# A change to a kernel

A Trainium2 kernel in Tile. Each change is traced through the code before it is run; then its result is given, and at the end why.

## The inputs

From the reference program:

~~~python
D_MODEL = 1024
BATCH = 1
SEQ = 256
DEPTH = 1
N_MEM = 256
D_FF = 2816
NORM_EPS = 1e-6
NEG_INF = -1e30
FORCE_SCORE = 1e4
NSA_HEADS = 8
NSA_GROUPS = 2
NSA_HPG = NSA_HEADS // NSA_GROUPS
NSA_HEAD_DIM = 64
CMP_BLOCK = 32
CMP_STRIDE = 16
CMP_HIDDEN = 256
SEL_BLOCK = 64
SEL_TOPK = 16
WINDOW = 512
WIN_QBLOCK = 128
SEL_QCHUNK = 16
REL_BUCKETS = 32
REL_MAX_DIST = 128
DN_HEADS = 4
DN_HEAD_DIM = 128
DN_CONV = 4
DN_CHUNK = 64
X_HEADS = 4
X_HEAD_DIM = 128
N_BRANCH = 3
NSA_Q = NSA_HEADS * NSA_HEAD_DIM
NSA_KV = NSA_GROUPS * NSA_HEAD_DIM
DN_W = DN_HEADS * DN_HEAD_DIM
X_W = X_HEADS * X_HEAD_DIM
IN_SPLITS = (NSA_Q, 6 * NSA_KV, 3 * NSA_HEADS, 3 * DN_W, DN_HEADS, DN_HEADS, DN_W, X_W)
IN_WIDTH = NSA_Q + 6 * NSA_KV + 3 * NSA_HEADS + 3 * DN_W + 2 * DN_HEADS + DN_W + X_W
DEPTH_2 = 2
D_CONV = D_MODEL // 2
D_POOL = D_MODEL // 2
CONV_K = 31
POOL_WINDOWS = (2, 4, 8, 16)
N_POOL_GROUPS = len(POOL_WINDOWS)
POOL_GROUP = D_POOL // N_POOL_GROUPS
N_BRANCHES = 2
def setup_inputs(seed=0):
    out = dict(first_inputs(seed))
    for name, value in second_inputs(seed + 1).items():
        if name != "x":
            out[name + "_2"] = value
    return out
def setup_inputs(seed=0):
    import zlib
    import numpy as np
    out = dict(_drawn_inputs(seed))
    spreads = {}
    factors = {'ffn1_pre_norm': 2.872,
     'ffn1_post_norm': 4.124,
     'cmp_pos_k': 8.0,
     'dn_out_norm': 3.703,
     'mem_norm': 8.0,
     'mix_post_norm': 4.019,
     'ffn2_pre_norm': 4.852,
     'ffn2_post_norm': 6.469,
     'mixer_norm_g_2': 5.493,
     'b_ada_2': 3.068,
     'conv_b_2': 8.0,
     'conv_ln_g_2': 8.0,
     'conv_ln_b_2': 8.0,
     'b_conv_out_2': 8.0,
     'pool_scale_2': 3.626,
     'ffn_norm_g_2': 3.329,
     'b_router_group_2': 8.0,
     'b_router_expert_2': 8.0}
    for name, (base, spread) in spreads.items():
        noise = np.random.default_rng([zlib.crc32(name.encode()), seed]).standard_normal(out[name].shape)
        drawn = base * np.exp(spread * noise) if base else spread * noise
        out[name] = jnp.asarray(drawn.astype(out[name].dtype))
    for name, factor in factors.items():
        out[name] = (out[name] * factor).astype(out[name].dtype)
    return out
~~~

## The kernel

This version passes the check below. Parts that the changes do not touch are left out, as marked.

~~~python
import numpy as np
from contextlib import ExitStack
import concourse.bass as bass
import concourse.bacc as bacc
import concourse.tile as tile
from concourse import mybir
from concourse.bass_utils import run_bass_kernel_spmd
F32 = mybir.dt.float32
F32R = mybir.dt.float32r
AF = mybir.ActivationFunctionType
ALU = mybir.AluOpType
AX = mybir.AxisListType
PSUM = bass.MemoryType.PSUM
T = 256
KD = 8
# ... lines 16 to 30 left out
class Packer:
    def __init__(self):
        self.parts = []
        self.off = {}
        self.width = 0
# ... lines 36 to 40 left out
        self.off[name] = (self.width, arr.shape[1])
# ... lines 42 to 44 left out
        return np.ascontiguousarray(np.concatenate(self.parts, 1).astype(np.float32, copy=False))
def pack_ffn(w_gate, w_up, w_down):
    wg = np.asarray(w_gate)
    both = np.concatenate([wg, np.asarray(w_up)], 1)
    nh = wg.shape[1] // 128
# ... lines 50 to 63 left out
    same = (i[:, None] // 64) == (i[None, :] // 64)
# ... lines 65 to 88 left out
W_IN_DN = 1304
def pack(inp):
    I = {n: np.asarray(v) for n, v in inp.items()}
    g = {n: Packer() for n in ("base", "mix", "l2")}
    base, mix = g["base"], g["mix"]
# ... lines 94 to 105 left out
    dn = W_IN_DN
# ... lines 107 to 119 left out
    wp = w[:, cols]
    d["win"] = blocks(wp, order_nk(KD, wp.shape[1] // 128))
    tk = np.concatenate([np.arange(512 + 3 * 128, 512 + 4 * 128), np.arange(512 + 5 * 128, 512 + 6 * 128),
# ... lines 123 to 129 left out
    for n in ("nsa", "dn", "mem"):
        wb = I["w_branch_" + n][0]
        if n == "nsa":
            perm = np.concatenate([np.concatenate([np.arange(c * 64, c * 64 + 64), np.arange((4 + c) * 64, (4 + c) * 64 + 64)]) for c in range(4)])
            wb = wb[perm]
# ... lines 135 to 163 left out
    for l in range(2):
# ... lines 165 to 180 left out
        d[f"ppw{l}"] = np.ascontiguousarray(pw.reshape(128, 1024))
# ... lines 182 to 184 left out
        d[f"edn{l}"] = np.ascontiguousarray(q("w_expert_down").reshape(32, 2, 128, 1024).transpose(0, 2, 1, 3).reshape(32, 128, 2048))
# ... lines 186 to 193 stand in the diff
        self.cp = es.enter_context(tc.tile_pool(name="const", bufs=1))
        self.ring = es.enter_context(tc.tile_pool(name="ring", bufs=ring))
# ... lines 196 to 201 stand in the diff
        self.load_consts("base", self.cp)
        zf = self.ring.tile([128, 2048], F32, name="zf", tag="raw")[:, 0:512]
        nc.vector.memset(zf, 0.0)
        self.zr = self.cp.tile([128, 512], F32R, name="zr")
        nc.vector.tensor_copy(self.zr, zf)
    def load_consts(self, grp, pool):
        w = sum(x[1] for x in self.off[grp].values())
        t = pool.tile([128, w], F32, name="c_" + grp, bufs=1)
# ... lines 210 to 219 stand in the diff
    S = C
    def load(self, ap, w=2048):
        pools = self.rings
        self.turn = (self.turn + 1) % sum(b for _, b in pools)
        i = self.turn
        for pool, b in pools:
            if i < b:
                break
            i -= b
# ... lines 229 to 254 stand in the diff
        nc.vector.tensor_tensor(lo, src, hi.bitcast(F32), ALU.subtract)
    def rsq(self, ss_ps, n, name):
        nc = self.nc
        s = self.t1([128, T], name + "s")
        r = self.wk.tile([128, T], F32, name=name, tag="rr", bufs=1)
        nc.scalar.activation(s, ss_ps, AF.Sqrt, bias=self.C("eps"), scale=1.0 / n)
        nc.vector.reciprocal(r, s)
        return r
    def sumsq(self, chunks, name):
        nc = self.nc
        ss = self.psw([128, T], name=name)
        n = len(chunks)
        for k, c in enumerate(chunks):
            sq = self.t1([128, T], "sq")
            nc.scalar.activation(sq, c, AF.Square)
            nc.tensor.matmul(ss, lhsT=self.C("ones"), rhs=sq, start=k == 0, stop=k == n - 1)
        return ss
    def normed(self, x, gain, name):
        nc = self.nc
        r = self.rsq(self.sumsq([x[:, k, :] for k in range(KD)], name + "ss"), 1024, name + "r")
        uh = self.b1.tile([128, KD, T], F32R, name="uh", tag="uh")
        ul = self.b1.tile([128, KD, T], F32R, name="ul", tag="ul")
        for k in range(KD):
            u = self.t1([128, T], "u")
# ... lines 279 to 305 stand in the diff
        NH = a[name + "_gu"].shape[0]
        self.zero_banks(acc)
        def down(jj, acts):
            w = self.wslot(a[name + "_dn"][jj])
            for n in range(KD):
                for i in range(2):
                    j = 2 * jj + i
                    out = acc[n // 2][:, n % 2, :]
                    self.mm3(out, w, i * KD + n, acts[i], 0, False, j == NH - 1 and n % 2 == 1)
        pend = None
        acts = []
        for j in range(NH):
            w = self.wslot(a[name + "_gu"][j])
            g = self.psw([128, 2, T], name="gu")
            for half in range(2):
                for k in range(KD):
                    self.mm3(g[:, half, :], w, half * KD + k, u, k, k == 0, k == KD - 1)
            sg = self.t1([128, T], "sg")
            nc.scalar.activation(sg, g[:, 0, :], AF.Silu)
            ac = self.t1([128, T], "ac")
            nc.vector.tensor_tensor(ac, sg, g[:, 1, :], ALU.mult)
            ah = self.wk.tile([128, 1, T], F32R, name="ah", tag="ah", bufs=5)
# ... lines 328 to 379 stand in the diff
        return self.wk.tile(shape, dt, name=name, tag="t2", bufs=self.n2)
    def t1(self, shape, name, dt=F32):
        return self.wk.tile(shape, dt, name=name, tag="t1", bufs=self.n1)
    def tr(self, out, in_, ident=None):
        n = in_.shape[0]
# ... lines 385 to 393 stand in the diff
        u = self.normed(x, "mix_pre_norm", "mp")
        uh, ul = u
# ... lines 396 to 417 stand in the diff
        sg = small([128, 2, 28], "sgate")
# ... lines 419 to 421 left out
        nc.vector.tensor_tensor(z, gab[:, :, 24:28], C("dtb").unsqueeze(1).to_broadcast([128, 2, 4]), ALU.add)
# ... lines 423 to 447 left out
        def wchunk(ci, name):
            sl = ci // 2
# ... lines 450 to 456 left out
        for ci in range(12):
# ... lines 458 to 486 left out
        for tt in range(2):
# ... lines 488 to 501 left out
        for tt in range(2):
# ... lines 503 to 510 left out
        for tt in range(2):
            tk = slice(tt * 128, tt * 128 + 128)
            pk = self.pc([128, 4, 128], "pk")
# ... lines 514 to 518 left out
            pv = self.pc([128, 4, 128], "pv")
# ... lines 520 to 559 left out
        for s in (2, 4, 8, 16, 32):
            for tt in range(2):
# ... lines 562 to 566 left out
                pt = self.pc([128, 4, 128], "pt")
# ... lines 568 to 576 left out
        for tt in range(2):
# ... lines 578 to 631 left out
        dnh, dnl = self.t4([128, 4, T], "dnh", F32R), self.t4([128, 4, T], "dnl", F32R)
# ... lines 633 to 635 left out
        for h2 in range(2):
            rb = self.pc([128, 2, T], "rbo")
            for j in range(2):
                h = h2 * 2 + j
                nc.tensor.matmul(rb[:, j, :], lhsT=C("ident")[0:4, h:h + 1].to_broadcast([4, 128]), rhs=ro, start=True, stop=True)
# ... lines 641 to 665 stand in the diff
                    pr_ = slice(par * 64, par * 64 + 64)
                    for hf in range(2):
                        src = ps[pr_, hf * 16:hf * 16 + 240].rearrange("p (c j r) -> p j c r", c=15, j=8, r=2)[:, :, :, par]
# ... lines 669 to 675 stand in the diff
            tt_ = self.t1([30, 256], "cth")
# ... lines 677 to 712 stand in the diff
                                 rhs=kcz.rearrange("p a b -> p (a b)"), start=True, stop=True)
        for tt in range(2):
            nb = (7, 15)[tt]
            o0 = (159, 31)[tt]
            lg = Pc[:, tt, :, :, 0:nb]
# ... lines 718 to 721 left out
            nc.vector.tensor_tensor(lg, lg, mx.unsqueeze(3).to_broadcast([128, 4, 2, nb]), ALU.subtract)
# ... lines 723 to 726 left out
            nc.vector.tensor_tensor(sm, sm, sg[:, tt, 0:8].rearrange("p (a c) -> p c a", a=2), ALU.mult)
# ... lines 728 to 742 stand in the diff
                    for g in range(2):
                        nc.vector.tensor_tensor(Pv[0][:, :, g, :], pl[0][:, :, g, :],
                                                Tb[g][:, c:c + 1, 128:256].to_broadcast([128, 2, 128]), ALU.add)
# ... lines 746 to 752 stand in the diff
                        Pg.append([P2[b_][:, g, :] for g in range(2)])
# ... lines 754 to 760 left out
                for b_, g in grp:
                    nc.scalar.activation(Pg[b_][g], Pg[b_][g], AF.Exp, bias=mx[:, b_, g:g + 1], accum_out=sm[:, b_, g:g + 1])
                nc.vector.reciprocal(sm, sm)
                nc.vector.tensor_tensor(sm, sm, sg[:, tt, 8:24].rearrange("p (b a c) -> p b a c", b=2, a=2)[:, :, :, c], ALU.mult)
                for b_, g in grp:
                    nc.gpsimd.tensor_scalar(Pg[b_][g], Pg[b_][g], sm[:, b_, g:g + 1], None, ALU.mult)
                nkt = tt + 1
# ... lines 768 to 855 stand in the diff
            h_, l_ = mgh[ci // 4][:, ci % 4, :], mgl[ci // 4][:, ci % 4, :]
            nc.scalar.mul(h_, mg[ci], 0.5)
            nc.vector.scalar_tensor_tensor(l_, mg[ci], 0.5, h_.bitcast(F32), ALU.mult, ALU.subtract)
# ... lines 859 to 895 stand in the diff
        sh = C(f"mod{l}")[:, which * 24:which * 24 + 8]
        for k in range(KD):
            u = self.t1([128, T], "u")
            nc.vector.scalar_tensor_tensor(u, x[:, k, :], C(f"modA{l}", which * 8 + k), r, ALU.mult, ALU.mult)
# ... lines 900 to 907 stand in the diff
        ul = wk.tile([128, KD, T], F32R, name="ul", tag="ul", bufs=1)
        for k, z, sh in self.modnorm(x, l, 0):
            nc.scalar.activation(uh[:, k, :], z, AF.Identity, bias=sh)
            nc.vector.scalar_tensor_tensor(ul[:, k, :], z, sh, uh[:, k, :].bitcast(F32), ALU.add, ALU.subtract)
        u = (uh, ul)
        slots = {}
        def chunk(ci, name):
            if ci // 2 not in slots:
                slots[ci // 2] = self.wslot(a[f"pin{l}"][ci // 2])
            ps = self.psw([128, T], name)
            self.dense(slots[ci // 2], (ci % 2) * KD, u, ps)
            return ps
# ... lines 920 to 925 stand in the diff
            nc.scalar.activation(t, pg, AF.Tanh, scale=0.5)
# ... lines 927 to 935 stand in the diff
            ps = chunk(8 + g, "pool")
            up = wk.tile([128, 16 + T], F32, name="up", tag="up", bufs=3)
            nc.gpsimd.memset(up[:, 0:16], 0.0)
            nc.scalar.copy(up[:, 16:], ps)
# ... lines 940 to 945 left out
            m = self.t1([128, T], "pm")
            nc.gpsimd.tensor_tensor(m[:, 0:16], s[:, 16:32], C("icount")[:, g * 16:g * 16 + 16], ALU.mult)
# ... lines 948 to 960 stand in the diff
            y = self.t1([128, T], "yb")
            nc.scalar.activation(y, ps, AF.Copy, scale=C(f"pool_scale{l}", ci))
            g = gt[8 + ci]
            nc.vector.scalar_tensor_tensor(g, g, 1.0, y, ALU.add, ALU.mult)
        ps = self.psw([128, T], "mu")
# ... lines 966 to 976 left out
        mh = wk.tile([128, KD, T], F32R, name="mh", tag="uh", bufs=1)
        ml = wk.tile([128, KD, T], F32R, name="ml", tag="ul", bufs=1)
        for sl in range(2):
            w = self.wslot(a[f"pco{l}"][sl])
            for i in range(4):
                ci = sl * 4 + i
# ... lines 983 to 991 left out
        for sl in range(4):
            w = self.wslot(a[f"pout{l}"][sl])
            for i in range(2):
                n = sl * 2 + i
                ps = self.psw([128, T], "xo")
                self.dense(w, i * KD, (mh, ml), ps)
# ... lines 998 to 1003 stand in the diff
        nc, a, C, wk = self.nc, self.a, self.C, self.wk
        def sm(shape, name):
            return wk.tile(shape, F32, name=name, bufs=1)
# ... lines 1007 to 1011 left out
        pl = self.psw([128, 2, 36], "rl")
        for tt in range(2):
# ... lines 1014 to 1018 left out
        for tt in range(2):
# ... lines 1020 to 1037 left out
        def first(out, v, m, n):
            tie = C(f"tie{n}").unsqueeze(1).to_broadcast([128, 2, n])
            t = sm([128, 2, n], f"fi{self.uid}")
            t2 = sm([128, 2], f"fj{self.uid}")
# ... lines 1042 to 1050 left out
        pr = sm([128, 2, 4, 8], "pr")
# ... lines 1052 to 1060 left out
        m2 = sm([128, 2], "m2")
# ... lines 1062 to 1064 left out
        e2 = sm([128, 2], "e2")
# ... lines 1066 to 1078 left out
        pk = self.psw([128, 2, 32], "rank")
# ... lines 1080 to 1102 left out
        acc = self.accs()
# ... lines 1104 to 1120 left out
        def up(p):
# ... lines 1122 to 1124 left out
            pt = self.psw([128, 256 + 4], "sT")
# ... lines 1126 to 1131 left out
            ST = wk.tile([128, T], F32R, name="ST", tag="ST", bufs=3)
# ... lines 1133 to 1136 left out
            ws = [[self.load(a[f"egu{l}"][2 * p + e, hf]) for hf in range(2)] for e in range(2)]
# ... lines 1138 to 1147 left out
        def dn(p, ST, cw, ac):
            wd = [self.load(a[f"edn{l}"][2 * p + e]) for e in range(2)]
            pt = self.psw([128, 2, 128], "aT")
# ... lines 1151 to 1218 left out
    def final(self, x, out):
        nc, C = self.nc, self.C
        with ExitStack() as es:
            self.phase("final", es)
            r = self.rsq(self.sumsq([x[:, k, :] for k in range(KD)], "fss"), 1024, "fr")
# ... lines 1224 to 1226 left out
            nc.sync.dma_start(out, o)
# ... lines 1228 to 1239 stand in the diff
        B = Body(tc, a, off, es)
        x = B.keep.tile([128, KD, T], F32, name="x")
# ... lines 1242 to 1253 stand in the diff
    d, off = pack(inputs)
    nc = bacc.Bacc("TRN2", target_bir_lowering=False, num_devices=1)
    arrays, aps = {}, {}
    for n, arr in d.items():
        arrays[f"in_{n}_dram"] = arr
        aps[n] = nc.dram_tensor(f"in_{n}_dram", arr.shape, mybir.dt.from_np(arr.dtype), kind="ExternalInput").ap()
# ... lines 1260 to 1265 left out
~~~

## The check

Each version is built for the chip and then run in the instruction-level simulator with its race detector on. The run must end, and the outputs must be finite and agree with the reference within bounds. A version can fail by a data race, a semaphore race, a deadlock, NaN or inf, wrong values, a read of memory that it has not written, or a refusal by the build. The simulator fills memory that was never written with NaN and refuses most reads of bytes that still belong to an earlier tile. Tile gives a tile its slot at its first write; tiles of one tag take their slots in the order in which the code first writes them, while other ready work may be reordered; a deadlock over slots is found when the kernel is built.

## Change 1, to the kernel above

~~~diff
--- before.py
+++ after.py
@@ -186,8 +186,22 @@
     for n, p in g.items():
         d["c_" + n] = p.array()
     return d, {n: p.off for n, p in g.items()}
+class Split:
+    def __init__(self, body, raw, hw, eng):
+        self.b, self.raw, self.hw, self.eng = body, raw, hw, eng
+        self.parts = [None, None]
+    def __getitem__(self, i):
+        if self.parts[i] is None:
+            b, hw = self.b, self.hw
+            hi = b.wk.tile([128, 1024], F32R, name="hi", tag="hi", bufs=b.nhl)
+            lo = b.wk.tile([128, 1024], F32R, name="lo", tag="lo", bufs=b.nhl)
+            src = self.raw[:, i * hw:(i + 1) * hw]
+            b.nc.scalar.copy(hi[:, 0:hw], src)
+            self.eng.tensor_tensor(lo[:, 0:hw], src, hi[:, 0:hw].bitcast(F32), ALU.subtract)
+            self.parts[i] = (hi, lo)
+        return self.parts[i]
 class Body:
-    def __init__(self, tc, a, off, es, ring=4, hl=2):
+    def __init__(self, tc, a, off, es, ring=4, hl=3):
         self.tc, self.nc, self.a, self.off = tc, tc.nc, a, off
         nc = tc.nc
         self.es = es
@@ -196,6 +210,7 @@
         self.rings = [(self.ring, ring)]
         self.turn = 0
         self.nhl = hl
+        self.loeng = nc.vector
         self.keep = es.enter_context(tc.tile_pool(name="keep", bufs=1))
         self.dram = es.enter_context(tc.tile_pool(name="dram", bufs=1, space=bass.MemoryType.DRAM))
         self.tiles = {}
@@ -210,10 +225,11 @@
         self.nc.scalar.dma_start(t, self.a["c_" + grp])
         for n, (o, ww) in self.off[grp].items():
             self.tiles[n] = t[:, o:o + ww]
-    def phase(self, name, es, n1=6):
+    def phase(self, name, es, n1=6, nw=4):
         self.wk = es.enter_context(self.tc.tile_pool(name=name, bufs=2, reuse_waits="tile"))
         self.ps = es.enter_context(self.tc.tile_pool(name=name + "ps", bufs=1, space=PSUM, reuse_waits="tile"))
         self.n1 = n1
+        self.nw = nw
     def C(self, name, i=None, n=1):
         t = self.tiles[name]
         return t if i is None else t[:, i:i + n]
@@ -229,26 +245,31 @@
         t = pool.tile([128, 2048], F32, name="raw", tag="raw")
         self.nc.sync.dma_start(t[:, 0:w], ap)
         return t
-    def split(self, raw, w=2048):
+    def split(self, raw, w=2048, eng=None):
+        return Split(self, raw, w // 2, eng or self.loeng)
+    def wslot(self, ap, eng=None):
+        return self.split(self.load(ap), eng=eng)
+    def mm3(self, out, w, b, x, k, start, stop):
         nc = self.nc
-        hi = self.wk.tile([128, 2048], F32R, name="hi", tag="hi", bufs=self.nhl)
-        lo = self.wk.tile([128, 2048], F32R, name="lo", tag="lo", bufs=self.nhl)
-        nc.scalar.copy(hi[:, 0:w], raw[:, 0:w])
-        nc.vector.tensor_tensor(lo[:, 0:w], raw[:, 0:w], hi[:, 0:w].bitcast(F32), ALU.subtract)
-        return hi, lo
-    def wslot(self, ap):
-        return self.split(self.load(ap))
-    def mm3(self, out, w, b, x, k, start, stop):
+        hi, lo = w[b // 8]
+        b = b % 8
+        xh, xl = x
+        wh, wl = hi[:, b * 128:(b + 1) * 128], lo[:, b * 128:(b + 1) * 128]
+        nc.tensor.matmul(out, lhsT=wh, rhs=xh[:, k, :], start=start, stop=False)
+        nc.tensor.matmul(out, lhsT=wh, rhs=xl[:, k, :], start=False, stop=False)
+        nc.tensor.matmul(out, lhsT=wl, rhs=xh[:, k, :], start=False, stop=stop)
+    def mm3t(self, out, w, k, n, x, tt, start, stop):
         nc = self.nc
         hi, lo = w
         xh, xl = x
-        wh, wl = hi[:, b * 128:(b + 1) * 128], lo[:, b * 128:(b + 1) * 128]
-        r = nc.tensor.matmul(out, lhsT=wh, rhs=xh[:, k, :], start=start, stop=False)
-        nc.tensor.matmul(out, lhsT=wh, rhs=xl[:, k, :], start=False, stop=False)
-        nc.tensor.matmul(out, lhsT=wl, rhs=xh[:, k, :], start=False, stop=stop)
-        return r
-    def psw(self, shape, name="w", dt=F32, bufs=4):
-        return self.ps.tile(shape, dt, name=name, tag="w", bufs=bufs)
+        tk = slice(tt * 128, tt * 128 + 128)
+        c = slice(k[1] * n, k[1] * n + n)
+        k = k[0]
+        nc.tensor.matmul(out, lhsT=xh[:, k, tk], rhs=hi[:, c], start=start, stop=False)
+        nc.tensor.matmul(out, lhsT=xh[:, k, tk], rhs=lo[:, c], start=False, stop=False)
+        nc.tensor.matmul(out, lhsT=xl[:, k, tk], rhs=hi[:, c], start=False, stop=stop)
+    def psw(self, shape, name="w", dt=F32):
+        return self.ps.tile(shape, dt, name=name, tag="w", bufs=self.nw)
     def xsplit(self, src, hi, lo):
         nc = self.nc
         nc.scalar.copy(hi, src)
@@ -279,27 +300,30 @@
             nc.vector.scalar_tensor_tensor(u, x[:, k, :], self.S(gain, k), r, ALU.mult, ALU.mult)
             self.xsplit(u, uh[:, k, :], ul[:, k, :])
         return uh, ul
-    def postnorm(self, x, h, gain, coef, name):
+    def postnorm(self, x, h, gain, name):
         nc = self.nc
         r = self.rsq(self.sumsq(h, name + "ss"), 1024, name + "r")
         for k in range(KD):
             t = self.t1([128, T], "t")
             nc.vector.scalar_tensor_tensor(t, h[k], self.S(gain, k), r, ALU.mult, ALU.mult)
-            if coef != 1.0:
-                nc.vector.scalar_tensor_tensor(x[:, k, :], t, coef, x[:, k, :], ALU.mult, ALU.add)
-            else:
-                nc.gpsimd.tensor_tensor(x[:, k, :], t, x[:, k, :], ALU.add)
+            (nc.vector if k % 3 == 2 else nc.gpsimd).tensor_tensor(x[:, k, :], t, x[:, k, :], ALU.add)
+    def half(self, name):
+        t = self.keep.tile([128, KD], F32, name="half_" + name)
+        self.nc.vector.tensor_scalar(t, self.C(name), 0.5, None, ALU.mult)
+        self.tiles["half_" + name] = t
+        return "half_" + name
     def accs(self):
         return [self.ps.tile([128, 2, T], F32, name=f"acc{i}", tag=f"acc{i}") for i in range(4)]
     def zero_banks(self, acc):
         for t in acc:
             self.nc.tensor.matmul(t.rearrange("p a b -> p (a b)"), lhsT=self.zr[:, 0:128], rhs=self.zr,
                                   start=True, stop=False)
-    def ffn(self, x, name):
+    def ffn(self, x, name, side=None, extra=8):
         with ExitStack() as es:
+            self.extra_ring(es, extra)
             self.phase(name, es)
-            self.ffn_body(x, name)
-    def ffn_body(self, x, name):
+            self.ffn_body(x, name, side)
+    def ffn_body(self, x, name, side, mid=None):
         nc, a = self.nc, self.a
         u = self.normed(x, name + "_pre_norm", name + "p")
         acc = self.accs()
@@ -328,52 +352,64 @@
             al = self.wk.tile([128, 1, T], F32R, name="al", tag="al", bufs=5)
             self.xsplit(ac, ah[:, 0, :], al[:, 0, :])
             acts.append((ah, al))
+            if side is not None:
+                next(side, None)
+                if j % 8 == 7:
+                    next(side, None)
             if pend is not None:
                 down(*pend)
                 pend = None
             if j % 2:
                 pend = (j // 2, acts)
                 acts = []
+            if j == 3 and mid:
+                mid()
         down(*pend)
+        for _ in side or ():
+            pass
         h = [acc[n // 2][:, n % 2, :] for n in range(KD)]
-        self.postnorm(x, h, name + "_post_norm", 0.5, name + "q")
+        self.postnorm(x, h, self.half(name + "_post_norm"), name + "q")
     def dense(self, w, b0, x, out, kn=KD):
         for k in range(kn):
             self.mm3(out, w, b0 + k, x, k, k == 0, k == kn - 1)
+    def mem_norm(self, es):
+        nc, a = self.nc, self.a
+        p = es.enter_context(self.tc.tile_pool(name="memx", bufs=1, reuse_waits="tile"))
+        m = p.tile([128, KD, T], F32, name="memx")
+        nc.scalar.dma_start(m, a["memT"])
+        r = self.rsq(self.sumsq([m[:, k, :] for k in range(KD)], "mss"), 1024, "mr")
+        mh = p.tile([128, KD, T], F32R, name="mh")
+        ml = p.tile([128, KD, T], F32R, name="ml")
+        for k in range(KD):
+            u = self.t1([128, T], "u")
+            nc.vector.scalar_tensor_tensor(u, m[:, k, :], self.C("mem_norm", k), r, ALU.mult, ALU.mult)
+            self.xsplit(u, mh[:, k, :], ml[:, k, :])
+        self.memn = (mh, ml)
     def mem_kv(self):
         nc, a = self.nc, self.a
-        with ExitStack() as es:
-            self.phase("memkv", es)
-            m = self.wk.tile([128, KD, T], F32, name="memx", bufs=1)
-            nc.scalar.dma_start(m, a["memT"])
-            r = self.rsq(self.sumsq([m[:, k, :] for k in range(KD)], "mss"), 1024, "mr")
-            mh = self.wk.tile([128, KD, T], F32R, name="mh", bufs=1)
-            ml = self.wk.tile([128, KD, T], F32R, name="ml", bufs=1)
-            for k in range(KD):
-                u = self.t1([128, T], "u")
-                nc.vector.scalar_tensor_tensor(u, m[:, k, :], self.C("mem_norm", k), r, ALU.mult, ALU.mult)
-                self.xsplit(u, mh[:, k, :], ml[:, k, :])
-            self.mK = self.b1.tile([128, 4, T], F32, name="mK")
-            self.mV = self.b1.tile([128, 2, 512], F32, name="mV")
-            for sl in range(2):
-                w = self.wslot(a["memk"][sl])
-                for i in range(2):
-                    ps = self.psw([128, T], name="mk")
-                    self.dense(w, i * KD, (mh, ml), ps)
-                    nc.scalar.copy(self.mK[:, sl * 2 + i, :], ps)
-            ws = [self.wslot(a["memv"][sl]) for sl in range(2)]
+        self.mK = self.b1.tile([128, 4, T], F32, name="mK")
+        self.mV = self.b1.tile([128, 2, 512], F32, name="mV")
+        for sl in range(2):
+            w = self.wslot(a["memk"][sl])
+            for i in range(2):
+                ps = self.psw([128, T], name="mk")
+                self.dense(w, i * KD, self.memn, ps)
+                nc.scalar.copy(self.mK[:, sl * 2 + i, :], ps)
+        ws = [self.wslot(a["memv"][sl]) for sl in range(2)]
+        ps = [self.psw([128, 512], name="mv") for _ in range(2)]
+        for k in range(KD):
             for tt in range(2):
-                ps = self.psw([128, 512], name="mv")
-                for k in range(KD):
-                    hi, lo = ws[k // 4]
-                    c = slice((k % 4) * 512, (k % 4) * 512 + 512)
-                    tk = slice(tt * 128, tt * 128 + 128)
-                    nc.tensor.matmul(ps, lhsT=mh[:, k, tk], rhs=hi[:, c], start=k == 0, stop=False)
-                    nc.tensor.matmul(ps, lhsT=mh[:, k, tk], rhs=lo[:, c], start=False, stop=False)
-                    nc.tensor.matmul(ps, lhsT=ml[:, k, tk], rhs=hi[:, c], start=False, stop=k == KD - 1)
-                nc.scalar.copy(self.mV[:, tt, :], ps)
+                self.mm3t(ps[tt], ws[k // 4][(k % 4) // 2], (k, k % 2), 512, self.memn, tt, k == 0, k == KD - 1)
+        for tt in range(2):
+            nc.scalar.copy(self.mV[:, tt, :], ps[tt])
     def pc(self, shape, name, dt=F32):
-        return self.ps.tile(shape, dt, name=name, tag="c", bufs=4)
+        return self.ps.tile(shape, dt, name=name, tag="c", bufs=3)
+    def pn(self, shape, name, dt=F32):
+        return self.ps.tile(shape, dt, name=name, tag="n", bufs=2)
+    def m4(self, shape, name, dt=F32):
+        return self.wk.tile(shape, dt, name=name, tag="m4", bufs=6)
+    def m2(self, shape, name, dt=F32):
+        return self.wk.tile(shape, dt, name=name, tag="m2", bufs=4)
     def t4(self, shape, name, dt=F32):
         return self.wk.tile(shape, dt, name=name, tag="t4", bufs=self.n4)
     def t2(self, shape, name, dt=F32):
@@ -385,9 +421,9 @@
         self.nc.tensor.transpose(out, in_, self.C("ident")[0:n, 0:n])
     def mixer(self, x, dbg=None):
         with ExitStack() as es:
-            self.phase("mixer", es)
+            self.phase("mixer", es, nw=3)
             self.load_consts("mix", self.wk)
-            self.n4, self.n2, self.n1 = 11, 8, 7
+            self.n4, self.n2, self.n1 = 8, 8, 6
             self.mixer_body(x, dbg)
     def mixer_body(self, x, dbg):
         nc, a, C = self.nc, self.a, self.C
@@ -396,22 +432,16 @@
         wk = self.wk
         def small(shape, name):
             return wk.tile(shape, F32, name=name, bufs=1)
-        ws = []
-        for s in range(2):
-            ws.append(self.split(self.load(a["wtok"][s], 1152), 1152))
+        ws = [self.split(self.load(a["wtok"][s], 1152), 1152) for s in range(2)]
         V = small([128, 2, 256], "V")
         gab = small([128, 2, 32], "gab")
+        ps = [self.psw([128, 288], name="tok") for _ in range(2)]
+        for k in range(KD):
+            for tt in range(2):
+                self.mm3t(ps[tt], ws[k // 4][(k % 4) // 2], (k, k % 2), 288, u, tt, k == 0, k == KD - 1)
         for tt in range(2):
-            ps = self.psw([128, 288], name="tok")
-            tk = slice(tt * 128, tt * 128 + 128)
-            for k in range(KD):
-                hi, lo = ws[k // 4]
-                c = slice((k % 4) * 288, (k % 4) * 288 + 288)
-                nc.tensor.matmul(ps, lhsT=uh[:, k, tk], rhs=hi[:, c], start=k == 0, stop=False)
-                nc.tensor.matmul(ps, lhsT=uh[:, k, tk], rhs=lo[:, c], start=False, stop=False)
-                nc.tensor.matmul(ps, lhsT=ul[:, k, tk], rhs=hi[:, c], start=False, stop=k == KD - 1)
-            nc.vector.tensor_copy(gab[:, tt, :], ps[:, 256:288])
-            nc.scalar.copy(V[:, tt, :], ps[:, 0:256])
+            nc.vector.tensor_copy(gab[:, tt, :], ps[tt][:, 256:288])
+            nc.scalar.copy(V[:, tt, :], ps[tt][:, 0:256])
         th = small([128, 2, 28], "th")
         nc.scalar.activation(th[:, :, 0:24], gab[:, :, 0:24], AF.Tanh, scale=0.5)
         nc.scalar.activation(th[:, :, 24:28], gab[:, :, 28:32], AF.Tanh, scale=0.5)
@@ -641,25 +671,25 @@
             tgt = z4[:, h2 * 2:h2 * 2 + 2, :]
             nc.vector.tensor_tensor(tgt, tgt, rb, ALU.mult)
             self.xsplit(tgt, dnh[:, h2 * 2:h2 * 2 + 2, :], dnl[:, h2 * 2:h2 * 2 + 2, :])
-        pr = self.pc([8, 384], "prel")
+        pr = self.pn([8, 384], "prel")
         nc.tensor.matmul(pr, lhsT=C("rel")[0:33, :], rhs=C("onehot")[0:33, :], start=True, stop=True)
         relr = small([8, 384], "relr")
         nc.vector.tensor_copy(relr, pr)
         dr = self.dram.tile([8, 384], F32, name="reld")
         nc.scalar.dma_start(dr, relr)
-        Tb = [self.t4([128, 4, 256], "Tb") for _ in range(2)]
+        Tb = [self.m4([128, 4, 256], "Tb") for _ in range(2)]
         for h2 in range(4):
-            G = self.t2([128, 2, 256], "G")
+            G = self.m2([128, 2, 256], "G")
             dap = dr[:, :]
             nc.scalar.dma_start(G, bass.AP(tensor=dap.tensor, offset=dap.offset + h2 * 768, ap=[[1, 128], [384, 2], [1, 256]]))
-            pf = self.pc([128, 512], "pf")
+            pf = self.pn([128, 512], "pf")
             nc.tensor.matmul(pf, lhsT=C("flip"), rhs=G.rearrange("p a b -> p (a b)"), start=True, stop=True)
             nc.scalar.copy(Tb[h2 // 2][:, (h2 % 2) * 2:(h2 % 2) * 2 + 2, :], pf.rearrange("p (a b) -> p a b", a=2))
         kcz = small([128, 2, 15], "kcz")
         nc.vector.memset(kcz, 0.0)
         vc = small([15, 2, 64], "vc")
         for vi, n in enumerate("kv"):
-            F = self.wk.tile([128, 16, 2, 15], F32, name="F", tag="F", bufs=2)
+            F = self.wk.tile([128, 16, 2, 15], F32, name="F", tag="F", bufs=1)
             for g in range(2):
                 ps = wchunk(12 + vi * 2 + g, "cmp")
                 for par in range(2):
@@ -669,7 +699,7 @@
                         pos = C("pos" + n)[pr_, hf * 8:hf * 8 + 8].unsqueeze(2).to_broadcast([64, 8, 15])
                         nc.vector.tensor_tensor(F[pr_, hf * 8:hf * 8 + 8, g, :], src, pos, ALU.add)
             w1 = [self.load(a["cw1" + n][i]) for i in range(2)]
-            ph = self.pc([30, 256], "ph")
+            ph = self.pn([30, 256], "ph")
             for j in range(16):
                 nc.tensor.matmul(ph, lhsT=F[:, j].rearrange("p g c -> p (g c)"), rhs=w1[j // 8][:, (j % 8) * 256:(j % 8) * 256 + 256],
                                  start=j == 0, stop=j == 15)
@@ -677,36 +707,36 @@
             nc.scalar.activation(tt_, ph, AF.Tanh, scale=0.5)
             hid = self.t1([30, 256], "hid")
             nc.vector.scalar_tensor_tensor(hid, tt_, 1.0, ph, ALU.add, ALU.mult)
-            pT = self.pc([128, 2, 30], "phT")
+            pT = self.pn([128, 2, 30], "phT")
             for kk in range(2):
                 self.tr(pT[:, kk, :], hid[:, kk * 128:kk * 128 + 128])
             hT = self.t1([128, 2, 30], "hT")
             nc.vector.tensor_scalar(hT, pT, 0.5, None, ALU.mult)
             if n == "k":
-                pk = self.pc([128, 30], "pkc")
+                pk = self.pn([128, 30], "pkc")
                 for kk in range(2):
                     nc.tensor.matmul(pk, lhsT=C("cw2k")[:, kk * 128:kk * 128 + 128], rhs=hT[:, kk, :], start=kk == 0, stop=kk == 1)
                 nc.vector.tensor_copy(kcz[0:64, 0, :], pk[0:64, 0:15])
                 nc.vector.tensor_copy(kcz[64:128, 1, :], pk[64:128, 15:30])
             else:
-                pv = self.pc([15, 2, 64], "pvc")
+                pv = self.pn([15, 2, 64], "pvc")
                 for g in range(2):
                     for kk in range(2):
                         nc.tensor.matmul(pv[:, g, :], lhsT=hT[:, kk, g * 15:g * 15 + 15], rhs=C("cw2v")[:, kk * 64:kk * 64 + 64],
                                          start=kk == 0, stop=kk == 1)
                 nc.vector.tensor_copy(vc, pv)
-        kz = self.t4([128, 2, 2, T], "kz")
+        kz = self.m4([128, 2, 2, T], "kz")
         nc.gpsimd.memset(kz, 0.0)
         for br_ in range(2):
             ps = wchunk(16 + br_, "ksw")
             nc.scalar.copy(kz[0:64, br_, 0, :], ps[0:64, :])
             nc.scalar.copy(kz[64:128, br_, 1, :], ps[64:128, :])
-        qT = self.t4([128, 4, T], "qT")
+        qT = self.m4([128, 4, T], "qT")
         for c in range(4):
             ps = wchunk(18 + c, "qc")
             nc.scalar.mul(qT[:, c, :], ps, 0.125)
-        plc = self.pc([128, 2, 4, 2, 15], "plc")
-        Pc = self.t2([128, 2, 4, 2, 15], "Pc")
+        plc = self.pn([128, 2, 4, 2, 15], "plc")
+        Pc = self.m2([128, 2, 4, 2, 15], "Pc")
         for tt in range(2):
             for c in range(4):
                 nc.tensor.matmul(plc[:, tt, c].rearrange("p a b -> p (a b)"), lhsT=qT[:, c, tt * 128:tt * 128 + 128],
@@ -728,15 +758,15 @@
             if tt == 0:
                 nc.vector.tensor_scalar(sm, sm, C("hasblk"), None, ALU.mult)
             nc.vector.tensor_tensor(lg, lg, sm.unsqueeze(3).to_broadcast([128, 4, 2, nb]), ALU.mult)
-        nh, nl = self.t4([128, 4, T], "nh", F32R), self.t4([128, 4, T], "nl", F32R)
+        nh, nl = self.m4([128, 4, T], "nh", F32R), self.m4([128, 4, T], "nl", F32R)
         for c in range(4):
-            po = self.pc([128, T], "po")
+            po = self.pn([128, T], "po")
             for tt in range(2):
                 nk = (tt + 1) * 128
-                P2 = [self.t2([128, 2, 256], "P2") for _ in range(2 if tt else 1)]
+                P2 = [self.m2([128, 2, 256], "P2") for _ in range(2 if tt else 1)]
                 grp = [(b_, g) for b_ in range(2) for g in range(2)]
                 if tt == 0:
-                    pl = [self.pc([128, 2, 2, 128], "pl")]
+                    pl = [self.pn([128, 2, 2, 128], "pl")]
                     nc.tensor.matmul(pl[0], lhsT=qT[:, c, 0:128], rhs=kz[:, :, :, 0:128], start=True, stop=True)
                     Pv = [P2[0].rearrange("p a (b k) -> p a b k", b=2)]
                     Pg = [[Pv[0][:, b_, g, :] for g in range(2)] for b_ in range(2)]
@@ -746,7 +776,7 @@
                 else:
                     pl, Pg = [], []
                     for b_ in range(2):
-                        p_ = self.pc([128, 2, 256], "pl")
+                        p_ = self.pn([128, 2, 256], "pl")
                         nc.tensor.matmul(p_, lhsT=qT[:, c, 128:256], rhs=kz[:, b_], start=True, stop=True)
                         for g in range(2):
                             nc.vector.tensor_tensor(P2[b_][:, g, :], p_[:, g, :], Tb[g][:, c, :], ALU.add)
@@ -768,88 +798,82 @@
                 nb = (7, 15)[tt]
                 PT = []
                 for kt in range(nkt):
-                    pT = self.pc([128, 2, 2, 128], "pT")
+                    pT = self.pn([128, 2, 2, 128], "pT")
                     for b_, g in grp:
                         self.tr(pT[:, b_, g, :], Pg[b_][g][:, kt * 128:kt * 128 + 128])
-                    t = self.t2([128, 2, 2, 128], "PT")
+                    t = self.m2([128, 2, 2, 128], "PT")
                     (nc.scalar.copy if kt else nc.vector.tensor_copy)(t, pT)
                     PT.append(t)
-                pcT = self.pc([15, 2, 128], "pcT")
+                pcT = self.pn([15, 2, 128], "pcT")
                 for g in range(2):
                     self.tr(pcT[0:nb, g, :], Pc[:, tt, c, g, 0:nb])
                 PcT = self.t1([15, 2, 128], "PcT")
                 nc.scalar.copy(PcT[0:nb], pcT[0:nb])
+                o_ = [po[g * 64:g * 64 + 64, tt * 128:tt * 128 + 128] for g in range(2)]
                 for g in range(2):
-                    o_ = po[g * 64:g * 64 + 64, tt * 128:tt * 128 + 128]
-                    nc.tensor.matmul(o_, lhsT=vc[0:nb, g, :], rhs=PcT[0:nb, g, :], start=True, stop=False)
-                    for kt in range(nkt):
-                        for b_ in range(2):
-                            nc.tensor.matmul(o_, lhsT=V[:, kt, b_ * 128 + g * 64:b_ * 128 + g * 64 + 64], rhs=PT[kt][:, b_, g, :],
+                    nc.tensor.matmul(o_[g], lhsT=vc[0:nb, g, :], rhs=PcT[0:nb, g, :], start=True, stop=False)
+                for kt in range(nkt):
+                    for b_ in range(2):
+                        for g in range(2):
+                            nc.tensor.matmul(o_[g], lhsT=V[:, kt, b_ * 128 + g * 64:b_ * 128 + g * 64 + 64], rhs=PT[kt][:, b_, g, :],
                                              start=False, stop=kt == nkt - 1 and b_ == 1)
             self.xsplit(po, nh[:, c, :], nl[:, c, :])
         if dbg:
             dbg("oN", nh.bitcast(F32))
             dbg("oD", dnh.bitcast(F32))
-        mh, ml = self.t4([128, 4, T], "mh", F32R), self.t4([128, 4, T], "ml", F32R)
+        mh, ml = self.m4([128, 4, T], "mh", F32R), self.m4([128, 4, T], "ml", F32R)
         for h in range(4):
             ps = wchunk(22 + h, "mq")
             qm = self.t1([128, T], "qm")
             nc.scalar.copy(qm, ps)
-            pl = self.pc([128, 2, 256], "plm")
+            pl = self.pn([128, 2, 256], "plm")
             for tt in range(2):
                 nc.tensor.matmul(pl[:, tt, :], lhsT=qm[:, tt * 128:tt * 128 + 128], rhs=self.mK[:, h, :], start=True, stop=True)
             mx = self.wk.tile([128, 2], F32, name="mmx", tag="mmx", bufs=2)
             sm = self.wk.tile([128, 2], F32, name="msm", tag="msm", bufs=2)
             nc.vector.tensor_reduce(mx, pl, AX.X, ALU.max, negate=True)
             nc.vector.tensor_scalar(mx, mx, DN_SCALE, None, ALU.mult)
-            P = self.t2([128, 2, 256], "Pm")
+            P = self.m2([128, 2, 256], "Pm")
             for tt in range(2):
                 nc.scalar.activation(P[:, tt, :], pl[:, tt, :], AF.Exp, bias=mx[:, tt:tt + 1], scale=DN_SCALE, accum_out=sm[:, tt:tt + 1])
             nc.vector.reciprocal(sm, sm)
             for tt in range(2):
                 nc.vector.tensor_scalar(P[:, tt, :], P[:, tt, :], sm[:, tt:tt + 1], None, ALU.mult)
-            pT = self.pc([128, 2, 256], "pTm")
+            pT = self.pn([128, 2, 256], "pTm")
             for kt in range(2):
                 for tt in range(2):
                     self.tr(pT[:, kt, tt * 128:tt * 128 + 128], P[:, tt, kt * 128:kt * 128 + 128])
-            PT = self.t2([128, 2, 256], "PTm")
+            PT = self.m2([128, 2, 256], "PTm")
             nc.vector.tensor_copy(PT, pT)
-            po = self.pc([128, T], "pom")
+            po = self.pn([128, T], "pom")
             for kt in range(2):
                 nc.tensor.matmul(po, lhsT=self.mV[:, kt, h * 128:h * 128 + 128], rhs=PT[:, kt, :], start=kt == 0, stop=kt == 1)
             self.xsplit(po, mh[:, h, :], ml[:, h, :])
         if dbg:
             dbg("oM", mh.bitcast(F32))
-        gt = {}
-        def gates(bi):
-            for sl in range(bi * 4, bi * 4 + 4):
-                w = self.wslot(a["wbg"][sl])
+        mg = [None] * KD
+        for n, bi, xs in (("nsa", 0, (nh, nl)), ("mem", 2, (mh, ml)), ("dn", 1, (dnh, dnl))):
+            for c2 in range(4):
+                if c2 % 2 == 0:
+                    wb = self.wslot(a["wb_" + n][c2 // 2])
+                w = self.wslot(a["wbg"][bi * 4 + c2])
+                ts = []
                 for i in range(2):
-                    ci = sl * 2 + i
                     ps = self.psw([128, T], name="bg")
                     self.dense(w, i * KD, u, ps)
-                    t = wk.tile([128, T], F32, name="gt", tag="gt", bufs=17)
+                    t = self.t1([128, T], "gt")
                     nc.scalar.activation(t, ps, AF.Tanh, scale=0.5)
-                    gt[ci] = t
-        gates(0)
-        gates(2)
-        mg = [None] * KD
-        for n, bi, xs in (("nsa", 0, (nh, nl)), ("mem", 2, (mh, ml)), ("dn", 1, (dnh, dnl))):
-            if bi == 1:
-                gates(1)
-            for sl in range(2):
-                w = self.wslot(a["wb_" + n][sl])
-                for i in range(4):
-                    ci = sl * 4 + i
+                    ts.append(t)
+                for i in range(2):
+                    ci, t = c2 * 2 + i, ts[i]
                     ps = self.psw([128, T], name="br")
-                    self.dense(w, i * 4, xs, ps, 4)
-                    g = gt[bi * 8 + ci]
-                    nc.vector.scalar_tensor_tensor(g, g, 1.0, ps, ALU.add, ALU.mult)
-                    if bi == 2:
-                        nc.gpsimd.tensor_tensor(g, g, gt[ci], ALU.add)
-                    if bi == 1:
-                        nc.vector.tensor_tensor(g, g, gt[16 + ci], ALU.add)
-                        mg[ci] = g
+                    self.dense(wb, (ci % 4) * 4, xs, ps, 4)
+                    if bi == 0:
+                        mg[ci] = wk.tile([128, T], F32, name="mg", tag="mg", bufs=8)
+                        nc.vector.scalar_tensor_tensor(mg[ci], t, 1.0, ps, ALU.add, ALU.mult)
+                    else:
+                        nc.vector.scalar_tensor_tensor(t, t, 1.0, ps, ALU.add, ALU.mult)
+                        nc.gpsimd.tensor_tensor(mg[ci], mg[ci], t, ALU.add)
         mgh = [self.t4([128, 4, T], "mgh", F32R) for _ in range(2)]
         mgl = [self.t4([128, 4, T], "mgl", F32R) for _ in range(2)]
         for ci in range(KD):
@@ -859,37 +883,43 @@
         hs = []
         for sl in range(4):
             w = self.wslot(a["wout"][sl])
-            ps = self.pc([128, 2, T], "ho")
+            ps = (self.pc if sl < 2 else self.pn)([128, 2, T], "ho")
             for i in range(2):
                 for k in range(KD):
                     self.mm3(ps[:, i, :], w, i * KD + k, (mgh[k // 4], mgl[k // 4]), k % 4, k == 0, k == KD - 1)
                 hs.append(ps[:, i, :])
-        self.postnorm(x, hs, "mix_post_norm", 1.0, "mq")
+        self.postnorm(x, hs, "mix_post_norm", "mq")
     def ada(self, l):
         nc, a, C = self.nc, self.a, self.C
-        with ExitStack() as es:
-            self.phase(f"ada{l}", es)
-            ca = self.wk.tile([128, KD], F32, name="ca", bufs=1)
-            nc.scalar.activation(ca, C("c"), AF.Silu)
-            mod = self.keep.tile([128, 48], F32, name=f"mod{l}")
-            for r in range(3):
-                ps = self.psw([128, 512], "ada")
-                for k in range(KD):
-                    w = self.load(a[f"ada{l}"][r * KD + k])
-                    for b in range(4):
-                        nc.tensor.matmul(ps[b * 32:b * 32 + 32], lhsT=ca[:, k:k + 1].to_broadcast([128, 32]),
-                                         rhs=w[:, b * 512:b * 512 + 512], start=k == 0, stop=k == KD - 1)
-                row = self.wk.tile([128, 512], F32, name="row", tag="row")
-                nc.scalar.copy(row, ps)
-                pt = self.psw([128, 4, 128], "adat")
-                for j in range(4):
-                    self.tr(pt[:, j, :], row[:, j * 128:j * 128 + 128])
-                nc.vector.tensor_copy(mod[:, r * 16:r * 16 + 16].rearrange("p (b j) -> p j b", j=4), pt[:, :, 0:128:32])
-            nc.vector.tensor_tensor(mod, mod, C(f"b_ada{l}"), ALU.add)
-            A = self.keep.tile([128, 16], F32, name=f"modA{l}")
-            nc.vector.scalar_tensor_tensor(A[:, 0:8], mod[:, 8:16], 1.0, C(f"mixer_norm_g{l}"), ALU.add, ALU.mult)
-            nc.vector.scalar_tensor_tensor(A[:, 8:16], mod[:, 32:40], 1.0, C(f"ffn_norm_g{l}"), ALU.add, ALU.mult)
-            self.tiles[f"mod{l}"], self.tiles[f"modA{l}"] = mod, A
+        ca = self.keep.tile([128, KD], F32, name=f"ca{l}")
+        nc.scalar.activation(ca, C("c"), AF.Silu)
+        mod = self.keep.tile([128, 48], F32, name=f"mod{l}")
+        for r in range(3):
+            ps = self.psw([128, 512], "ada")
+            for k in range(KD):
+                w = self.load(a[f"ada{l}"][r * KD + k])
+                for b in range(4):
+                    nc.tensor.matmul(ps[b * 32:b * 32 + 32], lhsT=ca[:, k:k + 1].to_broadcast([128, 32]),
+                                     rhs=w[:, b * 512:b * 512 + 512], start=k == 0, stop=k == KD - 1)
+                if k < KD - 1:
+                    yield
+            row = self.wk.tile([128, 512], F32, name="row", tag="row", bufs=1)
+            nc.scalar.copy(row, ps)
+            pt = self.psw([128, 4, 128], "adat")
+            for j in range(4):
+                self.tr(pt[:, j, :], row[:, j * 128:j * 128 + 128])
+            nc.vector.tensor_copy(mod[:, r * 16:r * 16 + 16].rearrange("p (b j) -> p j b", j=4), pt[:, :, 0:128:32])
+            if r == 2:
+                nc.vector.tensor_tensor(mod, mod, C(f"b_ada{l}"), ALU.add)
+                A = self.keep.tile([128, 16], F32, name=f"modA{l}")
+                nc.vector.scalar_tensor_tensor(A[:, 0:8], mod[:, 8:16], 1.0, C(f"mixer_norm_g{l}"), ALU.add, ALU.mult)
+                nc.vector.scalar_tensor_tensor(A[:, 8:16], mod[:, 32:40], 1.0, C(f"ffn_norm_g{l}"), ALU.add, ALU.mult)
+                self.tiles[f"mod{l}"], self.tiles[f"modA{l}"] = mod, A
+            yield
+    def extra_ring(self, es, n):
+        p = es.enter_context(self.tc.tile_pool(name="ringx", bufs=n, reuse_waits="tile"))
+        self.rings.append((p, n))
+        es.callback(lambda: self.rings.remove((p, n)))
     def modnorm(self, x, l, which):
         nc, C = self.nc, self.C
         r = self.rsq(self.sumsq([x[:, k, :] for k in range(KD)], "nss"), 1024, "nr")
@@ -900,8 +930,10 @@
             yield k, u, sh[:, k:k + 1]
     def mixer2(self, x, l, dbg=None):
         with ExitStack() as es:
-            self.phase(f"l{l}mix", es, n1=6)
+            self.phase(f"l{l}mix", es, n1=6, nw=8)
+            self.loeng = self.nc.gpsimd
             self.mixer2_body(x, l, dbg)
+            self.loeng = self.nc.vector
     def mixer2_body(self, x, l, dbg):
         nc, a, C, wk = self.nc, self.a, self.C, self.wk
         uh = wk.tile([128, KD, T], F32R, name="uh", tag="uh", bufs=1)
@@ -920,6 +952,14 @@
         vp = wk.tile([128, 4, 30 + T], F32, name="vp", bufs=1)
         nc.gpsimd.memset(vp[:, :, 0:30], 0.0)
         acc = wk.tile([128, 4, T], F32, name="cacc", bufs=1)
+        def conv():
+            for c in range(4):
+                nc.vector.tensor_scalar(acc[:, c, :], vp[:, c, 0:T], C(f"conv_w{l}", c * 31), C(f"conv_b{l}", c), ALU.mult, ALU.add)
+                for i in range(1, 31):
+                    nc.vector.scalar_tensor_tensor(acc[:, c, :], vp[:, c, i:i + T], C(f"conv_w{l}", c * 31 + i), acc[:, c, :], ALU.mult, ALU.add)
+                    if i % 7 == 0:
+                        yield
+        cv = conv()
         for c in range(4):
             pg = chunk(2 * c, "cg")
             t = self.t1([128, T], "t")
@@ -927,9 +967,16 @@
             nc.vector.tensor_scalar(t, t, 0.5, 0.5, ALU.mult, ALU.add)
             pa = chunk(2 * c + 1, "cap")
             nc.vector.tensor_tensor(vp[:, c, 30:], t, pa, ALU.mult)
-            nc.vector.tensor_scalar(acc[:, c, :], vp[:, c, 0:T], C(f"conv_w{l}", c * 31), C(f"conv_b{l}", c), ALU.mult, ALU.add)
-            for i in range(1, 31):
-                nc.vector.scalar_tensor_tensor(acc[:, c, :], vp[:, c, i:i + T], C(f"conv_w{l}", c * 31 + i), acc[:, c, :], ALU.mult, ALU.add)
+            next(cv)
+        gt = []
+        for ci in range(16):
+            ps = chunk(12 + ci, "gate")
+            t = wk.tile([128, T], F32, name="gt", tag="gt", bufs=16)
+            nc.scalar.activation(t, ps, AF.Tanh, scale=0.5)
+            gt.append(t)
+            next(cv, None)
+        for _ in cv:
+            pass
         plh = wk.tile([128, 4, T], F32R, name="plh", tag="plh", bufs=1)
         pll = wk.tile([128, 4, T], F32R, name="pll", tag="pll", bufs=1)
         for g in range(4):
@@ -948,13 +995,7 @@
             nc.gpsimd.tensor_tensor(m[:, 0:16], m[:, 0:16], up[:, 16:32], ALU.subtract)
             nc.vector.scalar_tensor_tensor(m[:, 16:], s[:, 32:], 1.0 / (2 << g), up[:, 32:], ALU.mult, ALU.subtract)
             self.xsplit(m, plh[:, g, :], pll[:, g, :])
-        gt = []
-        for ci in range(16):
-            ps = chunk(12 + ci, "gate")
-            t = wk.tile([128, T], F32, name="gt", tag="gt", bufs=16)
-            nc.scalar.activation(t, ps, AF.Tanh, scale=0.5)
-            gt.append(t)
-        wp = self.split(self.load(a[f"ppw{l}"], 1024), 1024)
+        wp = self.split(self.load(a[f"ppw{l}"], 1024))
         for ci in range(KD):
             ps = self.psw([128, T], "yb")
             self.mm3(ps, wp, ci, (plh, pll), ci // 2, True, True)
@@ -998,6 +1039,7 @@
                 nc.vector.scalar_tensor_tensor(x[:, n, :], ps, C(f"mod{l}", 16 + n), x[:, n, :], ALU.mult, ALU.add)
     def moe(self, x, l, dbg=None):
         with ExitStack() as es:
+            self.extra_ring(es, 2)
             self.phase(f"l{l}moe", es, n1=4)
             self.moe_body(x, l, dbg)
     def moe_body(self, x, l, dbg):
@@ -1228,12 +1270,10 @@
     def layers(self, x, dbg=None, ls=(0, 1), extra=8):
         with ExitStack() as es:
             self.load_consts("l2", es.enter_context(self.tc.tile_pool(name="l2c", bufs=1, reuse_waits="tile")))
-            p = es.enter_context(self.tc.tile_pool(name="ring2", bufs=extra, reuse_waits="tile"))
-            self.rings.append((p, extra))
+            self.extra_ring(es, extra)
             for l in ls:
                 self.mixer2(x, l, dbg)
                 self.moe(x, l, dbg)
-            self.rings.pop()
 def body(tc, a, off, out):
     nc = tc.nc
     with ExitStack() as es:
@@ -1242,12 +1282,13 @@
         nc.scalar.dma_start(x, a["xT"])
         with ExitStack() as e1:
             B.b1 = e1.enter_context(tc.tile_pool(name="b1", bufs=1))
-            B.ffn(x, "ffn1")
-            B.mem_kv()
-            B.ada(0)
+            with ExitStack() as e2:
+                B.extra_ring(e2, 6)
+                B.phase("ffn1", e2)
+                B.ffn_body(x, "ffn1", B.ada(0), lambda: B.mem_norm(e2))
+                B.mem_kv()
             B.mixer(x)
-            B.ada(1)
-            B.ffn(x, "ffn2")
+            B.ffn(x, "ffn2", B.ada(1))
         B.layers(x)
         B.final(x, out)
 def kernel(**inputs):
~~~

### Trace

1. Hunks in order.
- `Split` replaces the eager split: tags hi/lo become [128,1024] with `hl=3`, and each half is written at first index.
- `phase` gains `nw`, the buffer count of PSUM tag w.
- `mm3` indexes `w[b // 8]`. `mm3t` is new. `psw` uses `self.nw`.
- `postnorm` loses `coef`; `half` makes a keep tile.
- `ffn` gains an extra ring and `side`; `ffn_body` gains `side` and `mid`.
- `mem_norm` is separated from `mem_kv`, with its own pool memx.
- Tag c goes to 3 banks, and n (2 banks), m4 (6) and m2 (4) are new. n4 is 8 and n1 is 6. F has one buffer.
- The attention tiles move to n/m4/m2, and the `po` matmuls are interleaved over g.
- The gate loop is fused (tag mg, 8). `ho` uses c and n.
- `ada` becomes a generator. `extra_ring` is new.
- mixer2 gets nw=8, lo on GpSimd, `conv()` as a generator, and gates before pooling.
- moe gains a ring of 2. `body` is reordered.

2. Does each `mm3` index find its columns? Old block b covered columns b*128. Now half b//8 covers 1024 columns and `b = b % 8` indexes inside it. b=0 gives half 0 column 0; b=7 gives 896; b=8 gives half 1 column 0, raw 1024; b=15 gives raw 1920. Same columns. The ppw load fills only 1024 columns, but `split` defaults to hw=1024 and ci runs 0..7, so only part 0 is ever built. The unwritten half of raw is never read.

3. `mm3t`: at width 1152, hw=576=2*288. k=0: part 0, c=0:288. k=3: `(k % 4)//2`=1, c=288:576, raw 864:1152, the old 3*288. k=7 uses ws[1], part 1, the same offset. memv: hw=1024=2*512, k=5 gives ws[1] part 0, 512:1024. `c` is computed from `k[1]` before `k = k[0]`. The three products match the old ones.

4. Can three hi/lo buffers block? `down` alternates b=n and b=8+n, so two halves are live. The next request waits on halves whose readers are already written. In the gate loop the order is w part 0, w part 1, wb part; wb part 0 serves ci 0,1 and part 1 serves ci 2,3. At most two or three are live and none waits on a later one. The unsplit half of a raw tile keeps its ring slot: wb's stays through c2=1 while two wbg loads pass, and four ring slots cover that. The body of `wchunk` is left out; its `sl = ci // 2` pairs chunks.

5. PSUM totals. Mixer: w 3 + c 3 + n 2 = 8 banks. ffn: accs 4 + w 4 = 8. moe is the same in the printed lines. mixer2: w 8 alone. Whether the left-out delta-net lines hold more than three c tiles is not shown.

6. Tag n in the attention. For c=0, tt=0: pl is written and read into P2; pT is written and copied; pcT is written and copied; po gets its slot at `nc.tensor.matmul(o_[g], lhsT=vc...`. At tt=1 po holds one bank and the other serves p_ (b=0), p_ (b=1), pT, pT, pcT, each evacuated before the next is written. For c=1, pl takes the second bank while `xsplit(po...)` empties the first. c=3 is alike. No cycle.

7. Tag m2, four slots, looks short: at tt=1 there are Pc, two P2 and two PT, five tiles. In order: Pc, P2, P2 occupy three and PT for kt=0 takes the fourth. For kt=1 the transposes read both P2 into pT, which lies in PSUM and needs no m2 slot; those are P2's last printed reads. Then the copy to the second PT finds two slots freed. G's four tiles are consumed by the flip matmuls before Pc. The memory branch needs Pm and PTm. Five never have to coexist.

8. Tag m4, six slots: Tb, Tb, kz, qT, nh, nl fill it. mh and ml are first written in the memory branch, after all reads of Tb, kz and qT, none of which depends on mh. Closed by that order. The t4 users mgh, mgl are four tiles, written when dnh/dnl have at most their already issued readers left.

9. Interleaved accumulation in `po`: groups g=0 (partitions 0-63) and g=1 (64-127) are now open together in one bank. The Trainium skill's PSUM page says `first_mm` clears the bank only on the quadrants written, so g=1's start touches quadrants 2 and 3 alone. tt=1's start clears bits over tt=0's columns, but that data is finished and stays. Each g still gets one start and its stop at the last kt, b_=1. All lhsT start at partition 0; the two column positions may share a bank.

10. ada as a side job. NH=22 (2816/128). Calls: 22, plus j=7 and 15, 24 in all; yields are 3*8=24. r=0 starts at j=0; its eighth call (j=7) copies row, transposes, and yields. The ada bank is one of four w slots across trips; g takes another, and `adat` or `mss` a third. Any calls left over would be drained by `for _ in side or ()`. `row` and `psw` use the ffn phase's pools, open while the generator runs. mod0 and modA0 sit in keep and are registered at r=2, before layers. In the accumulating bank, each 32-row block has its own quadrant and start.

11. mem_norm runs at j==3 through `mid()`: memx is opened last on e2, so it closes first. mh/ml are written there and read in `mem_kv` inside e2. mK and mV live in b1, which stays open through the mixer. The two mv tiles are separate banks of w, both copied out after k=7.

12. postnorm: `half` writes 0.5*gain into [128,8] in keep, and `self.S(gain, k)` finds "half_..." because it is registered before return. 0.5*(h*g*r) equals h*(0.5g)*r. The mixer passes the plain gain. The GpSimd adds have SBUF operands only. `ho`: sl 0,1 take two of three c, sl 2,3 two of two n, and all live to postnorm, whose `ss` is in w.

13. Gates: for bi=0, mg = (t+1)*ps; later t=(t+1)*ps, then mg+=t on GpSimd in SBUF. Eight mg tiles for eight buffers. t1 holds two `gt` of six.

14. mixer2: the first `next(cv)` follows the write of vp[:,0]. The four calls in the loop reach tap 28 of c=0 only; c=1 begins in the gate loop when vp 1..3 are written. There are 16 yields, the loops give up to 20, then a drain. GpSimd forming lo reads raw and hi, both SBUF. gt has 16 tiles and 16 slots.

15. Space in the mixer, change in bytes: hi/lo -8192, t4 -12288, m4 +24576, m2 +8192, t1 -1024, gt to mg -9216, F -1920: +128. The small keep tiles (two halves, two ca, 32 B each) add 128 more. Growth is small and the total cannot be formed from the printed lines. ffn1: rings 80 KiB, memx 24, hi/lo 24, b1 24, ah/al 10, t1 6, x 8, about 5 more: near 181 KiB plus base constants, under about 208 unless those are large. moe adds 16 KiB to an unseen sum; that stays open.

16. Rings: `es.callback` removes the entry before its pool closes; `turn` is reduced modulo the current sum. In moe two pools named ringx are open at once; they are separate objects in `self.rings`, and no printed line looks a pool up by name.

17. Weighing. Nothing printed fails. Remaining risks are SBUF space in moe or the mixer, and three c banks in unseen delta-net lines. The riskiest new access is the second PT in four m2 slots, closed by `self.tr(pT[:, b_, g, :], Pg[b_][g]...)` finishing P2's reads before the copy. A pass is expected.

Verdict before the run: it passes the check (chance of passing: 79 in 100).

### Result

The version passed the check.

## Why change 1 passed

A near version deadlocked:

~~~text
DeadlockException: Deadlock detected!
Tile ho_6556 (needed by I-6557, InstMatmult from kernel.py::255) is waiting for a slot of tag 'c' of pool 'mixerps' (bufs=3); all of that tag's slots are held by ho_6379, ho_6438, ho_6497.
Tile raw_7225 (needed by I-7226, InstDMACopy from kernel.py::232) is waiting for a slot of tag 'raw' (without tag= or offset=, a tile's tag is its name) of pool 'ring' (bufs=4); all of that tag's slots are held by raw_6740, raw_6811, raw_6817, raw_7167.
If the tiles on a line above must be live at the same time, raise bufs= for their tag or give some of them another tag.
  line 1296, in kernel: with tile.TileContext(nc) as tc:
~~~

From that version to this one (the hunks that bear on the fault; 4 others are left out):

~~~diff
--- before.py
+++ after.py
@@ -878,5 +884,5 @@
         for sl in range(4):
             w = self.wslot(a["wout"][sl])
-            ps = self.pc([128, 2, T], "ho")
+            ps = (self.pc if sl < 2 else self.pn)([128, 2, T], "ho")
             for i in range(2):
                 for k in range(KD):
~~~

Most exposed was the output projection. `hs.append(ps[:, i, :])` keeps all four [128, 2, T] `ho` tiles live until `postnorm` reads them, while tag c now has `bufs=3`. The line `ps = (self.pc if sl < 2 else self.pn)([128, 2, T], "ho")` puts two in c (three slots) and two in n (two slots), and the sum of squares uses tag w, so no first write waits on a later reader.

The near version took all four from `self.pc`. Its message says so: `ho_6556` waits for tag 'c' (bufs=3), held by `ho_6379`, `ho_6438` and `ho_6497`. These are released only by `postnorm`, which needs the fourth. The `raw_7225` line is likely a consequence: loads further on queue behind weight tiles whose matmuls are stuck. That the lazy `Split` and gate-loop edits alone leave no deadlock is not run separately.

The kernel before the change had `bufs=4` for tag c, which fitted four tiles. The rule comes from the message and the stated slot behaviour: tiles live together need as many slots in their tag. The build found the deadlock, so no program reached a chip.

The trace in hindsight. Step 12 decided it: two `ho` tiles "take two of three c", two take "two of two n", all live to `postnorm`, with `ss` in w. Step 17 ranked the second `PT` as riskiest instead, though step 12 had already closed the real place. The recounts hold: 24 calls against 24 yields, +128 bytes in the mixer, near 181 KiB in ffn1, 16 conv yields against 20 calls. Steps 5 and 15 left the delta-net c tiles and the moe space to lines not printed; the pass settles both for the build. Steps 4 and 7 also pass over left-out lines (`wchunk`, the lines after the P2 adds).

To carry over. When a change lowers the `bufs` of a shared PSUM tag, find every loop that collects tiles of that tag in a list for a later reader, and count the tiles live at once against the new number.
